# Write mode of the indirect DMA that scatters the main expert blocks' rows to DRAM

A Trainium2 kernel in raw Bass, reviewed for correctness before it was run.

## The reference

~~~python
import jax, jax.numpy as jnp
from jax import lax
import numpy as np
D_MODEL = 1024
BATCH = 1
SEQ = 1024
DEPTH = 1
DEC_BATCH = 1
DEC_SEQ = 64
PAST_LEN = 2048
CHUNK = 64
N_META = 16
EPS = 1e-6
D_POOL = D_MODEL // 2
POOL_WINDOWS = (2, 4, 8, 16)
N_POOL_GROUPS = len(POOL_WINDOWS)
POOL_GROUP_DIM = D_POOL // N_POOL_GROUPS
POOL_PAD = max(POOL_WINDOWS) - 1
GLA_HEADS = 4
GLA_DK = D_MODEL // 16
GLA_DV = D_MODEL // 8
D_QK = GLA_HEADS * GLA_DK
D_V = GLA_HEADS * GLA_DV
GATE_RANK = 16
GATE_TAU = 16.0
D_MIX = D_POOL + D_V
IN_SPLITS = (D_POOL, D_POOL + D_QK, D_POOL + 2 * D_QK, D_POOL + 2 * D_QK + D_V, D_POOL + 2 * D_QK + 2 * D_V)
D_IN = D_POOL + 2 * D_QK + 2 * D_V + GATE_RANK
N_GROUPS = 4
EXPERTS_PER_GROUP = 8
N_EXPERTS = N_GROUPS * EXPERTS_PER_GROUP
D_EXPERT = D_MODEL // 2
MOE_BLOCK = 128
kernel_name = 'hybrid_pool_gla_hiermoe_stream_step'
def rmsnorm(x, g):
    xf = x.astype(jnp.float32)
    y = xf * lax.rsqrt(jnp.mean(xf * xf, axis=-1, keepdims=True) + EPS)
    return y * g.astype(jnp.float32)
def pool_mix(u, prefix, n_valid_prefix, w_pool, pool_scale):
    B, L, _ = u.shape
    ext = jnp.concatenate([prefix.astype(u.dtype), u], axis=1)
    cs = jnp.cumsum(ext.astype(jnp.float32), axis=1)
    cs = jnp.pad(cs, ((0, 0), (1, 0), (0, 0)))
    t = jnp.arange(L)
    outs = []
    for g, w in enumerate(POOL_WINDOWS):
        sl = slice(g * POOL_GROUP_DIM, (g + 1) * POOL_GROUP_DIM)
        s = cs[:, POOL_PAD + 1:POOL_PAD + 1 + L, sl] - cs[:, POOL_PAD + 1 - w:POOL_PAD + 1 - w + L, sl]
        cnt = jnp.minimum(t + n_valid_prefix + 1, w).astype(jnp.float32)
        outs.append(s / cnt[None, :, None])
    pooled = jnp.concatenate(outs, axis=-1) - u.astype(jnp.float32)
    pooled = pooled.reshape(B, L, N_POOL_GROUPS, POOL_GROUP_DIM)
    y = jnp.einsum('blgc,gcd->blgd', pooled, w_pool.astype(jnp.float32)).reshape(B, L, D_POOL)
    return y * pool_scale.astype(jnp.float32), ext[:, -POOL_PAD:]
def gla_chunked(q, k, v, log_a, s0, chunk):
    B, L, H, DK = q.shape
    DV = v.shape[-1]
    N = L // chunk
    q = q.reshape(B, N, chunk, H, DK)
    k = k.reshape(B, N, chunk, H, DK)
    v = v.reshape(B, N, chunk, H, DV)
    b = jnp.cumsum(log_a.reshape(B, N, chunk, H, DK), axis=2)
    b_last = b[:, :, -1]
    q_i = q * jnp.exp(b)
    k_i = k * jnp.exp(-b)
    scores = jnp.einsum('bnchk,bnshk->bnhcs', q_i, k_i)
    mask = jnp.tril(jnp.ones((chunk, chunk), dtype=bool))
    scores = jnp.where(mask, scores, 0.0)
    o_intra = jnp.einsum('bnhcs,bnshv->bnchv', scores, v)
    k_dec = k * jnp.exp(b_last[:, :, None] - b)
    kv = jnp.einsum('bnchk,bnchv->bnhkv', k_dec, v)
    decay = jnp.exp(b_last)
    def step(S, inp):
        dec, kvn = inp
        return dec[..., None] * S + kvn, S
    s_fin, s_in = lax.scan(step, s0, (jnp.moveaxis(decay, 1, 0), jnp.moveaxis(kv, 1, 0)))
    s_in = jnp.moveaxis(s_in, 0, 1)
    o_inter = jnp.einsum('bnchk,bnhkv->bnchv', q_i, s_in)
    return (o_intra + o_inter).reshape(B, L, H, DV), s_fin
def token_mixer(xn, pool_prefix, n_valid_prefix, s0, chunk, lead_pad,
                w_in, w_gate_up, b_gate, w_pool, pool_scale, gla_norm, w_out):
    B, L, _ = xn.shape
    f32 = jnp.float32
    proj = xn @ w_in
    u, q, k, v, r, z = jnp.split(proj, IN_SPLITS, axis=-1)
    pool_y, pool_state = pool_mix(u, pool_prefix, n_valid_prefix, w_pool, pool_scale)
    log_a = jax.nn.log_sigmoid(z.astype(f32) @ w_gate_up.astype(f32) + b_gate.astype(f32)) / GATE_TAU
    qh = q.astype(f32).reshape(B, L, GLA_HEADS, GLA_DK) * (GLA_DK ** -0.5)
    kh = k.astype(f32).reshape(B, L, GLA_HEADS, GLA_DK)
    vh = v.astype(f32).reshape(B, L, GLA_HEADS, GLA_DV)
    ah = log_a.reshape(B, L, GLA_HEADS, GLA_DK)
    if lead_pad:
        padw = ((0, 0), (lead_pad, 0), (0, 0), (0, 0))
        qh, kh, vh, ah = jnp.pad(qh, padw), jnp.pad(kh, padw), jnp.pad(vh, padw), jnp.pad(ah, padw)
    o, s_new = gla_chunked(qh, kh, vh, ah, s0.astype(f32), chunk)
    o = o[:, lead_pad:]
    o = o * lax.rsqrt(jnp.mean(o * o, axis=-1, keepdims=True) + EPS) * gla_norm.astype(f32).reshape(GLA_HEADS, GLA_DV)
    o = o.reshape(B, L, D_V) * jax.nn.silu(r.astype(f32))
    mix = jnp.concatenate([pool_y, o], axis=-1).astype(xn.dtype) @ w_out
    return mix, pool_state, s_new
def hier_moe(x, w_rg, b_rg, w_re, b_re, w_eg, w_eu, w_ed):
    T, D = x.shape
    xf = x.astype(jnp.float32)
    p_group = jax.nn.softmax(xf @ w_rg.astype(jnp.float32) + b_rg.astype(jnp.float32), axis=-1)
    g = jnp.argmax(p_group, axis=-1)
    p_g = jnp.max(p_group, axis=-1, keepdims=True)
    le = (xf @ w_re.astype(jnp.float32) + b_re.astype(jnp.float32)).reshape(T, N_GROUPS, EXPERTS_PER_GROUP)
    le_sel = jnp.einsum('tge,tg->te', le, jax.nn.one_hot(g, N_GROUPS, dtype=jnp.float32))
    top_v, top_i = lax.top_k(jax.nn.softmax(le_sel, axis=-1), 2)
    gates = p_g * top_v / jnp.sum(top_v, axis=-1, keepdims=True)
    expert = g[:, None].astype(jnp.int32) * EXPERTS_PER_GROUP + top_i.astype(jnp.int32)
    A = 2 * T
    flat_e = expert.reshape(-1)
    flat_gate = gates.reshape(-1)
    order = jnp.argsort(flat_e)
    sorted_e = flat_e[order]
    counts = jnp.bincount(flat_e, length=N_EXPERTS)
    padded = (counts + MOE_BLOCK - 1) // MOE_BLOCK * MOE_BLOCK
    start = jnp.cumsum(counts) - counts
    ends = jnp.cumsum(padded)
    pstart = ends - padded
    dest = pstart[sorted_e] + jnp.arange(A) - start[sorted_e]
    R = (A + N_EXPERTS * (MOE_BLOCK - 1) + MOE_BLOCK - 1) // MOE_BLOCK * MOE_BLOCK
    NB = R // MOE_BLOCK
    slot_tok = jnp.full((R,), T, jnp.int32).at[dest].set((order // 2).astype(jnp.int32))
    slot_gate = jnp.zeros((R,), jnp.float32).at[dest].set(flat_gate[order])
    block_e = jnp.clip(jnp.searchsorted(ends, jnp.arange(NB) * MOE_BLOCK, side='right'), 0, N_EXPERTS - 1)
    x_pad = jnp.concatenate([x, jnp.zeros((1, D), x.dtype)], axis=0)
    xs = x_pad[slot_tok].reshape(NB, MOE_BLOCK, D)
    def expert_block(args):
        xb, e = args
        h = jax.nn.silu(xb @ w_eg[e]) * (xb @ w_eu[e])
        return h @ w_ed[e]
    ys = lax.map(expert_block, (xs, block_e)).reshape(R, D)
    ys = ys.astype(jnp.float32) * slot_gate[:, None]
    out = jax.ops.segment_sum(ys, slot_tok, num_segments=T + 1)[:T]
    return out.astype(x.dtype)
def encoder_layer(x, pool_prefix, n_valid_prefix, s0, chunk, lead_pad,
                  norm_mix, w_in, w_gate_up, b_gate, w_pool, pool_scale, gla_norm, w_out,
                  norm_ffn, w_rg, b_rg, w_re, b_re, w_eg, w_eu, w_ed):
    B, L, D = x.shape
    xn = rmsnorm(x, norm_mix).astype(x.dtype)
    mix, pool_state, s_new = token_mixer(xn, pool_prefix, n_valid_prefix, s0, chunk, lead_pad,
                                         w_in, w_gate_up, b_gate, w_pool, pool_scale, gla_norm, w_out)
    h = x + mix.astype(x.dtype)
    hn = rmsnorm(h, norm_ffn).astype(x.dtype).reshape(B * L, D)
    h = h + hier_moe(hn, w_rg, b_rg, w_re, b_re, w_eg, w_eu, w_ed).reshape(B, L, D)
    return h, pool_state, s_new
def setup_inputs(seed: int = 0) -> dict:
    key = jax.random.key(seed)
    ks = jax.random.split(key, 24)
    n = lambda i, shape: jax.random.normal(ks[i], shape, jnp.float32)
    return {
        'x_prompt': n(0, (BATCH, SEQ, D_MODEL)),
        'x_sample': n(1, (DEC_BATCH, DEC_SEQ, D_MODEL)),
        'state_pool': n(2, (DEPTH, DEC_BATCH, POOL_PAD, D_POOL)),
        'state_gla': n(3, (DEPTH, DEC_BATCH, GLA_HEADS, GLA_DK, GLA_DV)),
        'meta_tokens': n(4, (N_META, D_MODEL)),
        'norm_mix': 1.0 + 0.02 * n(5, (DEPTH, D_MODEL)),
        'w_in': n(6, (DEPTH, D_MODEL, D_IN)) * D_MODEL ** -0.5,
        'w_gate_up': n(7, (DEPTH, GATE_RANK, D_QK)) * GATE_RANK ** -0.5,
        'b_gate': 0.1 * n(8, (DEPTH, D_QK)),
        'w_pool': n(9, (DEPTH, N_POOL_GROUPS, POOL_GROUP_DIM, POOL_GROUP_DIM)) * POOL_GROUP_DIM ** -0.5,
        'pool_scale': 1.0 + 0.02 * n(10, (DEPTH, D_POOL)),
        'gla_norm': 1.0 + 0.02 * n(11, (DEPTH, D_V)),
        'w_out': n(12, (DEPTH, D_MIX, D_MODEL)) * D_MIX ** -0.5,
        'norm_ffn': 1.0 + 0.02 * n(13, (DEPTH, D_MODEL)),
        'w_router_group': n(14, (DEPTH, D_MODEL, N_GROUPS)) * D_MODEL ** -0.5,
        'b_router_group': 0.01 * n(15, (DEPTH, N_GROUPS)),
        'w_router_expert': n(16, (DEPTH, D_MODEL, N_EXPERTS)) * D_MODEL ** -0.5,
        'b_router_expert': 0.01 * n(17, (DEPTH, N_EXPERTS)),
        'w_expert_gate': n(18, (DEPTH, N_EXPERTS, D_MODEL, D_EXPERT)) * D_MODEL ** -0.5,
        'w_expert_up': n(19, (DEPTH, N_EXPERTS, D_MODEL, D_EXPERT)) * D_MODEL ** -0.5,
        'w_expert_down': n(20, (DEPTH, N_EXPERTS, D_EXPERT, D_MODEL)) * D_EXPERT ** -0.5,
        'norm_final': 1.0 + 0.02 * n(21, (D_MODEL,)),
    }
def reference(x_prompt, x_sample, state_pool, state_gla, meta_tokens, norm_mix, w_in, w_gate_up, b_gate,
              w_pool, pool_scale, gla_norm, w_out, norm_ffn, w_router_group, b_router_group,
              w_router_expert, b_router_expert, w_expert_gate, w_expert_up, w_expert_down, norm_final):
    B = x_prompt.shape[0]
    meta = jnp.broadcast_to(meta_tokens.astype(x_prompt.dtype)[None], (B, N_META, D_MODEL))
    hp = jnp.concatenate([meta, x_prompt], axis=1)
    hs = x_sample
    zero_pool = jnp.zeros((B, POOL_PAD, D_POOL), x_prompt.dtype)
    zero_gla = jnp.zeros((B, GLA_HEADS, GLA_DK, GLA_DV), jnp.float32)
    pool_p, gla_p, pool_s, gla_s = [], [], [], []
    for l in range(DEPTH):
        lw = (norm_mix[l], w_in[l], w_gate_up[l], b_gate[l], w_pool[l], pool_scale[l], gla_norm[l], w_out[l],
              norm_ffn[l], w_router_group[l], b_router_group[l], w_router_expert[l], b_router_expert[l],
              w_expert_gate[l], w_expert_up[l], w_expert_down[l])
        hp, sp, gp = encoder_layer(hp, zero_pool, 0, zero_gla, CHUNK, CHUNK - N_META, *lw)
        hs, ss, gs = encoder_layer(hs, state_pool[l], POOL_PAD, state_gla[l], hs.shape[1], 0, *lw)
        pool_p.append(sp)
        gla_p.append(gp)
        pool_s.append(ss)
        gla_s.append(gs)
    y_prompt = rmsnorm(hp[:, N_META:], norm_final).astype(x_prompt.dtype)
    y_sample = rmsnorm(hs, norm_final).astype(x_sample.dtype)
    return (y_prompt, y_sample, jnp.stack(pool_p), jnp.stack(gla_p), jnp.stack(pool_s), jnp.stack(gla_s))
_drawn_inputs = setup_inputs
def setup_inputs(seed=0):
    import zlib
    import numpy as np
    out = dict(_drawn_inputs(seed))
    spreads = {}
    factors = {'gla_norm': 8.667,
     'b_router_group': 64.0,
     'b_router_expert': 5.051,
     'norm_final': 7.523,
     'pool_scale': 5.149,
     'norm_ffn': 2.994}
    for name, (base, spread) in spreads.items():
        noise = np.random.default_rng([zlib.crc32(name.encode()), seed]).standard_normal(out[name].shape)
        drawn = base * np.exp(spread * noise) if base else spread * noise
        out[name] = __import__('jax').numpy.asarray(drawn.astype(out[name].dtype))
    for name, factor in factors.items():
        out[name] = (out[name] * factor).astype(out[name].dtype)
    return out
~~~

## The kernel before

This version passed the check below.

Parts that the change does not touch are left out, as marked.

~~~python
from contextlib import ExitStack
import concourse.bass as bass
from concourse import mybir
import numpy as np
F32 = mybir.dt.float32
BF16 = mybir.dt.bfloat16
I32 = mybir.dt.int32
ALU = mybir.AluOpType
ACT = mybir.ActivationFunctionType
AX = mybir.AxisListType
P = 128
D = 1024
KD = D // P
SEQ = 1024
SAMPLE = 64
CHUNK = 64
META = 16
PADS = CHUNK - META
TILES = (SAMPLE + PADS + META + SEQ) // P
EPS = 1e-6
D_POOL = D // 2
WINDOWS = (2, 4, 8, 16)
NG = len(WINDOWS)
HIST = max(WINDOWS) - 1
HEADS = 4
DK = D // 16
DV = D // 8
PAIRS = HEADS // 2
D_QK = HEADS * DK
D_V = HEADS * DV
RANK = 16
TAU = 16.0
D_IN = D_POOL + 2 * D_QK + 2 * D_V + RANK
U0, Q0, K0, V0, R0, Z0 = (0, D_POOL, D_POOL + D_QK, D_POOL + 2 * D_QK, D_POOL + 2 * D_QK + D_V, D_POOL + 2 * D_QK + 2 * D_V)
GROUPS = 4
PER_GROUP = 8
NE = GROUPS * PER_GROUP
FF = D // 2
KF = FF // P
NL = GROUPS + NE
BLOCK = 96
TOKENS = SAMPLE + META + SEQ
PICKS = 2
EXTRA_PER_E = (TOKENS - 1) // BLOCK
EXTRA = (PICKS * TOKENS - 1) // BLOCK
PICK_ROWS = PICKS * TILES * P
OUT_ROWS = [SAMPLE] + [P] * (TILES - 1)
NO_ROW = 4096
SPREAD = 16
RUN = BLOCK // SPREAD
BIG = 3.0e38
TG = 32
TGS = BLOCK // TG
OWN = 3 * D // 8
REST = D // 4
REST_AT = [(6, 0), (7, 0), (6, REST)]
assert TGS * TG == BLOCK == P - TG and 2 * OWN + REST == D
_WIDTHS = [("ident", P), ("keep", PAIRS * P), ("causal", P), ("before", P), ("count_fix", NG * META),
           ("iota_block", BLOCK), ("iota_e", NE), ("first_g", GROUPS), ("first_e", PER_GROUP), ("pick", PICKS),
           ("valid", 1), ("block_edge", EXTRA_PER_E), ("iota_x", EXTRA), ("edge_x", EXTRA)]
COL = {}
# ... lines 62 to 65 left out
N_CONST = _at
# ... lines 67 to 108 left out
def build(nc, x_all, state_pool, state_gla, norm_mix, w_in, w_gate_up, b_gate, w_pool, pool_scale, gla_norm, w_out,
          norm_ffn, w_router, b_router, w_eg, w_eu, w_ed, norm_final, const,
          y_prompt, y_sample, pool_prompt, gla_prompt, pool_sample, gla_sample):
    hn_dram = nc.dram_tensor("hn_rows", (PICK_ROWS, D), F32, kind="Internal").ap()
    y_dram = nc.dram_tensor("pick_rows", (PICK_ROWS, D), F32, kind="Internal").ap()
    with ExitStack() as ctx:
        def sb(name, shape, dt=F32):
            return ctx.enter_context(nc.sbuf_tensor(name, shape, dt))
        def sem(name):
            return ctx.enter_context(nc.semaphore(name))
        bank = [ctx.enter_context(nc.psum_tensor(f"bank{n}", [P, 512], F32)) for n in range(8)]
# ... lines 120 to 125 left out
        EW = KD * FF
# ... lines 127 to 190 left out
        M = sb("M", [P, PICKS, GROUPS, PER_GROUP])
        M_bf = sb("M_bf", [P, NE], BF16)
        M_tok = sb("M_tok", [P, PICKS, NE])
        R = sb("R", [P, NE])
        prod = sb("prod", [P, PICKS, NE])
        prod_e = sb("prod_e", [P, PICKS, NE])
        at_rank = sb("at_rank", [P, PICKS, BLOCK])
        counts = sb("counts", [P, NE])
        token = sb("token", [P, PICKS])
        rk = sb("rk", [P, PICKS])
        rank_all = sb("rank_all", [P, TILES, PICKS])
        e_all = sb("e_all", [P, TILES, PICKS])
        gate_all = sb("gate_all", [P, TILES, PICKS])
        idx_f = sb("idx_f", [BLOCK, NE])
        idx_i = sb("idx_i", [BLOCK, NE], I32)
        NP = TILES * PICKS
        free_work = gate_work[:, :, :, :].rearrange("p s a n -> p (s a n)")
        at = [0, NP * NE, NP * NE + EXTRA * NE]
        is_e = free_work[:, at[0]:at[1]].rearrange("p (n e) -> p n e", e=NE)
        own_x = free_work[:, at[1]:at[2]].rearrange("p (n e) -> p n e", e=NE)
        over = free_work[:, 0:NE * EXTRA_PER_E].rearrange("p (e n) -> p e n", e=NE)
        n_extra = sb("n_extra", [P, NE])
        upto = sb("upto", [P, NE])
        base_e = sb("base_e", [P, NE])
        slot_f = sb("slot_f", [P, NP])
        slot_t = sb("slot_t", [P, 2, NP])
        steer = sb("steer", [1, 1 + EXTRA], I32)
        x_of = sb("x_of", [P, EXTRA])
        v_spare = kz_v[:, :]
        spare = window_work[:, :, :, :].rearrange("p s g n -> p (s g n)")
        rows = [spare[0:BLOCK, 0:D], xs[0:BLOCK, :, :].rearrange("p k n -> p (k n)")]
        rowsT = [xnT[:, :, 0:BLOCK], hnT[:, :, 0:BLOCK]]
        sig = mixT[:, 0:3, :].rearrange("p k n -> p (k n)")
        gs = mixT[:, 3:6, :].rearrange("p k n -> p (k n)")
        hid = [osq[:, 0:3, :].rearrange("p k n -> p (k n)"), silu_r[:, 0:3, :].rearrange("p k n -> p (k n)")]
        ye = [v_spare[0:BLOCK, :], hs[0:BLOCK, :, :].rearrange("p k n -> p (k n)")]
        NH = KF * BLOCK
        assert NH <= 3 * P
        rows_idx = [sb(f"rows_idx{b}", [BLOCK, 1], I32) for b in range(2)]
        pick_idx = [sb(f"pick_idx{b}", [BLOCK, 1], I32) for b in range(2)]
        idx_xf = sb("idx_xf", [BLOCK, EXTRA])
        idx_xi = sb("idx_xi", [BLOCK, EXTRA], I32)
        x_lo = sb("x_lo", [P, EXTRA])
        x_hi = sb("x_hi", [P, EXTRA])
        x_at = sb("x_at", [P, 4])
        def lot(n):
            return arena[:, n * D:(n + 1) * D]
        y1 = [lot(2 * i) for i in range(TILES)]
        y2 = [lot(2 * i + 1) for i in range(TILES)]
        g_fin = lot(2 * TILES)
        fss = sb("fss", [P, TILES])
        names = ("""consts_in first_small_in small_in history_in x0_in x1_in x_rest_in w_z_in w_qk_in w_u_in w_r_in w_v_in
            w_out_in w_out_scaled hn_stored
            pe_xT pe_z pe_gate pe_qk pe_u pe_r pe_v pe_pool pe_kT pe_scores pe_kv pe_o pe_ones pe_wout pe_hT
            pe_router pe_rank pe_idx pe_hist_T pe_small_T
            setup_dve setup_pool w_up_zero z_ready qk_ready ge_ready eb_ready enb_ready edec_ready u_ready er_ready v_ready kz_ready
            osq_ready rs_ready xs_ready hs_ready rexp_ready
            xnT_ready ga_ready cum_ready dec_ready qi_ready ki_ready kdec_ready sums_ready pooled_ready silu_ready
            mixp_ready mixo_ready h_added hnT_ready logits_ready routes_ready onehot_ready sc_ready sB_ready sA_ready idx_added
            u_kept s_sample_ready pool_out_ready outs_stored idx_ready slots_ready
            parted dve_front dve_back dve_back_o dve_rank dve_once dve_moe dve_fin act_front act_back act_once act_fin history_kept pool_steps
            pe_eT pe_g pe_u2 pe_d sig_ready hid_ready eT_ready ye_ready row_idx_ready
            x_tab_dve x_tab_pe x_idx_ready x_w x_rows x_pe x_dve x_act x_stored x_pool pick_idx_ready
            fin_ready frstd_ready g_fin_in""").split()
        s = {n: sem(n) for n in names}
        g_in = [sem(f"g_in{b}") for b in range(2)]
        u_in = [sem(f"u_in{b}") for b in range(2)]
        d_in = [sem(f"d_in{b}") for b in range(2)]
        rows_in = [sem(f"rows_in{b}") for b in range(2)]
        ye_stored = [sem(f"ye_stored{b}") for b in range(2)]
        y_in = [sem(f"y_in{i}") for i in range(TILES)]
        out_ready = [sem(f"out_ready{i}") for i in range(TILES)]
        w_in_v = w_in.rearrange("(p k) n -> p k n", k=KD)
        ZQ = 4
        ZC = P // ZQ
        SMALL, FIRST_SMALL = 11 + ZQ, 3 + ZQ
        TABLE_STEPS = 10
        X_STEPS = 6
        YE_STEPS = 2 + TGS
        block = ctx.enter_context(nc.Block())
        @block.sync
        def _(sp):
            x_tiles = x_all.rearrange("(t p) n -> p t n", p=P)
            sp.dma_start(h_all[:, 0, :], x_tiles[:, 0, :]).then_inc(s["x0_in"], 16)
            sp.dma_start(cst[:, :], const).then_inc(s["consts_in"], 16)
            small = [
                (g_mix[:, :], norm_mix.rearrange("(p k) -> p k", k=KD)),
                (g_ffn[:, :], norm_ffn.rearrange("(p k) -> p k", k=KD)),
                (b_gate_sb[:, :], b_gate.rearrange("(g p) -> p g", p=P)),
                *[(w_up_sb[q * ZC + ZC - RANK:(q + 1) * ZC, :], w_gate_up) for q in range(ZQ)],
                (pool_in, state_pool),
                (sA[:, 0, :], state_gla[0:2].rearrange("h k v -> (h k) v")),
                (sA[:, 1, :], state_gla[2:4].rearrange("h k v -> (h k) v")),
                (mix_scale[:, 0:NG], pool_scale.rearrange("(g p) -> p g", p=P)),
                (mix_scale[:, NG:], gla_norm.rearrange("(g p) -> p g", p=P)),
                (w_pool_sb[:, :, :], w_pool.rearrange("g c d -> c g d")),
                (w_r_sb[:, :, :], w_router.rearrange("(p k) n -> p k n", k=KD)),
                (b_r_sb[:, :], b_router.partition_broadcast(P)),
            ]
            assert len(small) == SMALL
            def load_w_in(name, a, b):
                sp.dma_start(w_in_sb[:, :, a:b], w_in_v[:, :, a:b]).then_inc(s[name], 16)
            with nc.allow_non_contiguous_dma("vectors of a few elements per partition"):
                sp.wait_ge(s["w_up_zero"], 1)
                for out, src in small[:FIRST_SMALL]:
                    sp.dma_start(out, src).then_inc(s["first_small_in"], 16)
                load_w_in("w_z_in", D_IN - ZC, D_IN)
                load_w_in("w_qk_in", Q0, V0)
                load_w_in("w_u_in", U0, Q0)
                for out, src in small[FIRST_SMALL:]:
                    sp.dma_start(out, src).then_inc(s["small_in"], 16)
                load_w_in("w_r_in", R0, D_IN - ZC)
                sp.dma_start(h_all[:, 1, :], x_tiles[:, 1, :]).then_inc(s["x1_in"], 16)
                load_w_in("w_v_in", V0, R0)
            sp.dma_start(w_out_sb, w_out.rearrange("(k p) n -> p k n", p=P)).then_inc(s["w_out_in"], 16)
            sp.dma_start(h_all[:, 2:, :], x_tiles[:, 2:, :]).then_inc(s["x_rest_in"], 16)
            sp.wait_ge(s["s_sample_ready"], 1)
            with nc.allow_non_contiguous_dma("state of the sample"):
                for p in range(PAIRS):
                    sp.dma_start(gla_sample[2 * p:2 * p + 2].rearrange("h k v -> (h k) v"), s_sample[:, p, :]).then_inc(s["outs_stored"], 16)
            def load_weights(t, b):
                e = 2 * t + b
                sp.dma_start(wg[b], w_eg[bass.ds(e * D, D), :].rearrange("(p k) n -> p k n", k=KD)).then_inc(g_in[b], 16)
                if isinstance(t, int) and b == 1:
                    sp.wait_ge(s["pe_wout"], TILES)
                if not isinstance(t, int):
                    sp.wait_ge(s["pe_u2"], 2 * (e - 1))
                sp.dma_start(wu[b], w_eu[bass.ds(e * D, D), :].rearrange("(p k) n -> p k n", k=KD)).then_inc(u_in[b], 16)
                if not isinstance(t, int):
                    sp.wait_ge(s["pe_d"], e - 1)
                sp.dma_start(wd[b], w_ed[bass.ds(e * FF, FF), :].rearrange("(k p) n -> p k n", p=P)).then_inc(d_in[b], 16)
            sp.wait_ge(s["pe_v"], TILES)
            load_weights(0, 0)
            load_weights(0, 1)
            sp.wait_ge(s["sA_ready"], TILES)
            for p in range(PAIRS):
                sp.dma_start(gla_prompt[2 * p:2 * p + 2].rearrange("h k v -> (h k) v"), sA[:, p, :]).then_inc(s["outs_stored"], 16)
            sp.wait_ge(s["pool_out_ready"], 2)
            sp.dma_start(pool_sample, pool_out[0]).then_inc(s["outs_stored"], 16)
            sp.dma_start(pool_prompt, pool_out[1]).then_inc(s["outs_stored"], 16)
            with sp.Fori(1, NE // 2) as t:
                for b in range(2):
                    sp.wait_ge(s["pe_g"], 2 * t + b - 1)
                    load_weights(t, b)
            sp.wait_ge(s["slots_ready"], 1)
            n_x = sp.value_load(steer[0:1, 0:1], min_val=0, max_val=EXTRA)
            sp.wait_ge(s["pe_d"], NE)
            with sp.If(n_x > 0):
                with sp.Fori(0, EXTRA) as n:
                    with sp.If(n < n_x):
                        e = sp.value_load(steer[0:1, bass.ds(n + 1, 1)], min_val=0, max_val=NE - 1)
                        sp.dma_start(wg[0], w_eg[bass.ds(e * D, D), :].rearrange("(p k) n -> p k n", k=KD)).then_inc(s["x_w"], 16)
                        sp.dma_start(wu[0], w_eu[bass.ds(e * D, D), :].rearrange("(p k) n -> p k n", k=KD)).then_inc(s["x_w"], 16)
                        sp.dma_start(wd[0], w_ed[bass.ds(e * FF, FF), :].rearrange("(k p) n -> p k n", p=P)).then_inc(s["x_w"], 16)
                        wait_parted(sp, s["x_stored"], 16 * n + 16, s["parted"])
            sp.dma_start(g_fin, norm_final.partition_broadcast(P)).then_inc(s["g_fin_in"], 16)
            for b in range(2):
                sp.wait_ge(ye_stored[b], 16 * (NE // 2))
            for i in range(TILES):
                for k, y in ((0, y1[i]), (1, y2[i])):
                    at_row = (k * TILES + i) * P
                    sp.dma_start(y[0:OUT_ROWS[i], :], y_dram[at_row:at_row + OUT_ROWS[i], :]).then_inc(y_in[i], 16)
            for i in range(TILES):
                sp.wait_ge(out_ready[i], 1)
                if i == 0:
                    sp.dma_start(y_sample, y2[i][0:SAMPLE, :]).then_inc(s["outs_stored"], 16)
                else:
                    sp.dma_start(y_prompt[(i - 1) * P:i * P, :], y2[i]).then_inc(s["outs_stored"], 16)
            sp.wait_ge(s["outs_stored"], 16 * (2 * PAIRS + 2 + TILES))
        @block.gpsimd
        def _(pool):
            pool.memset(w_up_sb[:, :], 0.0).then_inc(s["w_up_zero"], 1)
            pool.memset(sc[:, :, :], 0.0).then_inc(s["setup_pool"], 1)
            pool.memset(sB[:, :, :], 0.0).then_inc(s["setup_pool"], 1)
            pool.memset(sum2[:, :, 0:1], 0.0).then_inc(s["setup_pool"], 1)
            def windows(i, first=False):
                pool.wait_ge(s["u_ready"], i + 1)
                w = HIST + P
                g = s["pool_steps"]
                nc.gpsimd.tensor_tensor(sum2[:, :, 1:w], u_ext[:, :, 1:w], u_ext[:, :, 0:w - 1], ALU.add).then_inc(g, 1)
                pool.wait_ge(g, 3 * i + 1)
                nc.gpsimd.tensor_tensor(sum4[:, 1:, 3:w], sum2[:, 1:, 3:w], sum2[:, 1:, 1:w - 2], ALU.add).then_inc(g, 1)
                pool.wait_ge(g, 3 * i + 2)
                nc.gpsimd.tensor_tensor(sum2[:, 2:, 7:w], sum4[:, 2:, 7:w], sum4[:, 2:, 3:w - 4], ALU.add).then_inc(g, 1)
                pool.wait_ge(g, 3 * i + 3)
                nc.gpsimd.tensor_tensor(sum4[:, 3:, 15:w], sum2[:, 3:, 15:w], sum2[:, 3:, 7:w - 8], ALU.add).then_inc(s["sums_ready"], 1)
            pool.wait_ge(s["history_in"], 1)
            windows(0)
            with pool.Fori(1, TILES) as i:
                windows(i)
            pool.wait_ge(s["idx_ready"], 1)
            pool.wait_ge(s["hn_stored"], 16 * PICKS * TILES)
            def gather(t, b):
                e = 2 * t + b
                nc.gpsimd.tensor_copy(rows_idx[b][:, :], idx_i[:, bass.ds(e, 1)]).then_inc(s["row_idx_ready"], 1)
                wait_parted(pool, s["row_idx_ready"], e + 1, s["parted"])
                nc.gpsimd.indirect_dma_start(rows[b], None, hn_dram, bass.IndirectOffsetOnAxis(ap=rows_idx[b][:, :], axis=0),
                                             bounds_check=PICK_ROWS - 1, oob_is_err=False).then_inc(rows_in[b], 16)
            def scatter(t, b, first=False):
                e = 2 * t + b
                if not first:
                    wait_parted(pool, ye_stored[b], 16 * t, s["parted"])
                nc.gpsimd.tensor_copy(pick_idx[b][:, :], idx_i[:, bass.ds(e, 1)]).then_inc(s["pick_idx_ready"], 1)
                wait_parted(pool, s["pick_idx_ready"], e + 1, s["parted"])
                wait_parted(pool, s["ye_ready"], YE_STEPS * (e + 1), s["parted"])
                nc.gpsimd.indirect_dma_start(y_dram, bass.IndirectOffsetOnAxis(ap=pick_idx[b][:, :], axis=0), ye[b], None,
                                             bounds_check=PICK_ROWS - 1, oob_is_err=False).then_inc(ye_stored[b], 16)
            gather(0, 0)
            gather(0, 1)
            pool.wait_ge(s["pe_eT"], 1)
            gather(1, 0)
            pool.wait_ge(s["pe_eT"], 2)
            gather(1, 1)
            scatter(0, 0, first=True)
            scatter(0, 1, first=True)
            with pool.Fori(2, NE // 2) as t:
                for b in range(2):
                    wait_parted(pool, s["pe_eT"], 2 * t + b - 1, s["parted"])
                    gather(t, b)
                    scatter(t - 1, b)
            for b in range(2):
                scatter(NE // 2 - 1, b)
            pool.wait_ge(s["slots_ready"], 1)
            n_x = pool.value_load(steer[0:1, 0:1], min_val=0, max_val=EXTRA)
            pool.wait_ge(s["x_idx_ready"], 1)
            pool.wait_ge(s["pe_eT"], NE)
            with pool.If(n_x > 0):
                with pool.Fori(0, EXTRA) as n:
                    with pool.If(n < n_x):
                        nc.gpsimd.tensor_copy(rows_idx[0][:, :], idx_xi[:, bass.ds(n, 1)]).then_inc(s["x_pool"], 1)
                        wait_parted(pool, s["x_pool"], n + 1, s["parted"])
                        nc.gpsimd.indirect_dma_start(rows[0], None, hn_dram, bass.IndirectOffsetOnAxis(ap=rows_idx[0][:, :], axis=0),
                                                     bounds_check=PICK_ROWS - 1, oob_is_err=False).then_inc(s["x_rows"], 16)
                        wait_parted(pool, s["x_act"], (1 + YE_STEPS) * (n + 1), s["parted"])
                        nc.gpsimd.indirect_dma_start(y_dram, bass.IndirectOffsetOnAxis(ap=rows_idx[0][:, :], axis=0), ye[0], None,
                                                     bounds_check=PICK_ROWS - 1, oob_is_err=False).then_inc(s["x_stored"], 16)
                        wait_parted(pool, s["x_stored"], 16 * n + 16, s["parted"])
        @block.scalar
        def _(act):
            A = nc.scalar.activation
            front = Steps(act, s["act_front"])
            back = Steps(act, s["act_back"])
            once = Steps(act, s["act_once"])
            final = Steps(act, s["act_fin"])
            def rstd(steps, x, squares, out):
                steps.then(A(squares, x, ACT.Square, scale=D ** -0.5, accum_out=out))
                steps.then(A(out, out, ACT.Ln, bias=eps[:, 0:1]))
                steps(A(out, out, ACT.Exp, scale=-0.5))
                wait_parted(act, steps.sem, steps.base + steps.n, s["parted"])
            def x_scale(steps, i, first=False):
                x = h_all[:, bass.ds(i, 1), :]
                if not first:
                    wait_parted(act, s["pe_xT"], 2 * i, s["parted"])
                rstd(steps, x.rearrange("p a n -> p (a n)"), xs[:, :, :].rearrange("p k n -> p (k n)"), xss[:, 0:1])
                A(xs[:, :, :], x.rearrange("t a (p k) -> t (a k) p", k=KD), ACT.Copy, scale=xss[:, 0:1]).then_inc(s["xs_ready"], 1)
            def scale_w_out(a, b):
                for k in range(a, b):
                    A(w_out_sb[:, k, :], w_out_sb[:, k, :], ACT.Copy, scale=mix_scale[:, k:k + 1]).then_inc(s["w_out_scaled"], 1)
            def front_z(i, first=False):
                act.wait_ge(s["pe_z"], i + 1)
                if not first:
                    act.wait_ge(s["pe_gate"], i)
                A(z_sb[:, :], bank[3][:, 0:P], ACT.Copy).then_inc(s["z_ready"], 1)
            def front_gates(i, first=False):
                act.wait_ge(s["pe_qk"], i + 1)
                if not first:
                    act.wait_ge(s["kdec_ready"], i)
                A(qk[:, :, :, :].rearrange("p a b n -> p (a b n)"), bank[2][:, :], ACT.Copy).then_inc(s["qk_ready"], 1)
                act.wait_ge(s["ga_ready"], i + 1)
                front.then(A(ge[:, :, :], ga[:, :, :], ACT.Exp, scale=-1.0))
                A(ge[:, :, :], ge[:, :, :], ACT.Ln, bias=1.0).then_inc(s["ge_ready"], 1)
                act.wait_ge(s["cum_ready"], i + 1)
                A(eb[:, :, :].rearrange("p a n -> p (a n)"), cum[:, :], ACT.Exp, scale=1.0 / TAU).then_inc(s["eb_ready"], 1)
                A(enb[:, :, :].rearrange("p a n -> p (a n)"), cum[:, :], ACT.Exp, scale=-1.0 / TAU).then_inc(s["enb_ready"], 1)
                act.wait_ge(s["dec_ready"], i + 1)
                A(dec[:, :], dec[:, :], ACT.Exp, scale=1.0 / TAU).then_inc(s["edec_ready"], 1)
            def front_u(i, first=False):
                if not first:
                    act.wait_ge(s["pooled_ready"], i)
                    act.wait_ge(s["u_kept"], 1)
                    A(u_ext[:, :, 0:HIST], u_ext[:, :, P:P + HIST], ACT.Copy).then_inc(s["history_kept"], 1)
                    act.wait_ge(s["history_kept"], i)
                act.wait_ge(s["pe_u"], i + 1)
                A(u_ext[:, :, HIST:HIST + P], bank[4][:, :].rearrange("p (g n) -> p g n", g=NG), ACT.Copy).then_inc(s["u_ready"], 1)
            def front_r(i, first=False):
                act.wait_ge(s["pe_r"], i + 1)
                if not first:
                    act.wait_ge(s["mixo_ready"], i)
                A(er[:, :, :].rearrange("p h n -> p (h n)"), bank[5][:, :], ACT.Exp, scale=-1.0).then_inc(s["er_ready"], 1)
            def front_pool(i, first=False):
                act.wait_ge(s["pe_pool"], i + 1)
                if not first:
                    act.wait_ge(s["pe_wout"], i)
                A(mixT[:, 0:NG, :].rearrange("p g n -> p (g n)"), bank[4][:, :], ACT.Copy).then_inc(s["mixp_ready"], 1)
            def front_end(i, first=False):
                act.wait_ge(s["pe_v"], i + 1)
                if not first:
                    act.wait_ge(s["pe_o"], i)
                A(v_sb[:, :], bank[6][:, :], ACT.Copy).then_inc(s["v_ready"], 1)
                act.wait_ge(s["pe_kT"], i + 1)
                A(kz[:, :], bank[2][:, 0:PAIRS * P], ACT.Copy).then_inc(s["kz_ready"], 1)
                act.wait_ge(s["pe_o"], i + 1)
                if not first:
                    act.wait_ge(s["pe_ones"], i)
                for r in range(2):
                    A(osq[:, r::2, :], o_of(r), ACT.Square).then_inc(s["osq_ready"], 1)
            def back_h(j, first=False):
                act.wait_ge(s["h_added"], j + 1)
                if not first:
                    act.wait_ge(s["pe_hT"], 2 * j)
                    wait_parted(act, s["hn_stored"], 16 * PICKS * j, s["parted"])
                h = h_all[:, bass.ds(j, 1), :]
                rstd(back, h.rearrange("p a n -> p (a n)"), hs[:, :, :].rearrange("p k n -> p (k n)"), hss[:, 0:1])
                A(hs[:, :, :], h.rearrange("t a (p k) -> t (a k) p", k=KD), ACT.Copy, scale=hss[:, 0:1]).then_inc(s["hs_ready"], 1)
                act.wait_ge(s["hs_ready"], j + 1)
                for k in range(PICKS):
                    act.dma_start(hn_dram[bass.ds(k * TILES * P + j * P, P), :], hs[:, :, :].rearrange("p k n -> p (k n)")).then_inc(s["hn_stored"], 16)
            def back_o(j):
                act.wait_ge(s["pe_ones"], j + 1)
                flat = rs[:, :, :].rearrange("p h n -> p (h n)")
                back.then(A(flat, bank[5][:, :], ACT.Ln, bias=eps[:, 0:1]))
                A(flat, flat, ACT.Exp, scale=-0.5).then_inc(s["rs_ready"], 1)
            def back_router(j):
                act.wait_ge(s["logits_ready"], j + 1)
                A(eG[:, :], dG[:, :], ACT.Exp, accum_out=rt[:, 8:9]).then_inc(s["rexp_ready"], 1)
                A(rt[:, 9:10], rt[:, 7:8], ACT.Exp).then_inc(s["rexp_ready"], 1)
            def body(i, first=False, last=False, second=False):
                front.begin(i)
                front_z(i, first)
                if not first:
                    back.begin(i - 1)
                    back_o(i - 1)
                if second:
                    scale_w_out(2, KD - 1)
                if not (first or second):
                    back_router(i - 2)
                front_gates(i, first)
                if second:
                    scale_w_out(KD - 1, KD)
                front_u(i, first)
                if first:
                    act.wait_ge(s["x1_in"], 16)
                if second:
                    act.wait_ge(s["x_rest_in"], 16)
                if not last:
                    x_scale(front, i + 1)
                front_r(i, first)
                front_pool(i, first)
                if not first:
                    back_h(i - 1, second)
                    back.end()
                front_end(i, first)
                if not last:
                    front.end()
            nc.scalar.preload_act_table_set("natural_log_exp_and_others")
            act.wait_ge(s["x0_in"], 16)
            act.wait_ge(s["setup_dve"], 4)
            x_scale(once, 0, True)
            body(0, first=True)
            act.wait_ge(s["w_out_in"], 16)
            act.wait_ge(s["small_in"], 16 * (SMALL - FIRST_SMALL))
            scale_w_out(0, 2)
            body(1, second=True)
            with act.Fori(2, TILES - 1) as i:
                body(i)
            body(TILES - 1, last=True)
            back.begin(TILES - 1)
            back_o(TILES - 1)
            back_router(TILES - 2)
            back_h(TILES - 1)
            back_router(TILES - 1)
            def expert(t, b, first=False):
                e = 2 * t + b
                act.wait_ge(s["pe_g"], e + 1)
                if not (first and b == 0):
                    act.wait_ge(s["hid_ready"], 2 * e)
                A(sig[:, 0:NH], bank[2 + b][:, 0:NH], ACT.Exp, scale=-1.0).then_inc(s["sig_ready"], 1)
                act.wait_ge(s["pe_d"], e + 1)
                if not first:
                    act.wait_ge(ye_stored[b], 16 * t)
                for half in range(2):
                    A(ye[b][:, half * OWN:(half + 1) * OWN], bank[6 + half][0:BLOCK, 0:OWN], ACT.Copy).then_inc(s["ye_ready"], 1)
                for g, (n, c) in enumerate(REST_AT):
                    A(ye[b][g * TG:(g + 1) * TG, 2 * OWN:D], bank[n][BLOCK:P, c:c + REST], ACT.Copy).then_inc(s["ye_ready"], 1)
            act.wait_ge(s["hn_stored"], 16 * PICKS * TILES)
            expert(0, 0, True)
            expert(0, 1, True)
            with act.Fori(1, NE // 2) as t:
                expert(t, 0)
                expert(t, 1)
            act.wait_ge(s["slots_ready"], 1)
            n_x = act.value_load(steer[0:1, 0:1], min_val=0, max_val=EXTRA)
            act.wait_ge(s["hid_ready"], 2 * NE)
            act.wait_ge(ye_stored[0], 16 * (NE // 2))
            with act.If(n_x > 0):
                with act.Fori(0, EXTRA) as n:
                    with act.If(n < n_x):
                        act.wait_ge(s["x_pe"], 4 * n + 2)
                        A(sig[:, 0:NH], bank[2][:, 0:NH], ACT.Exp, scale=-1.0).then_inc(s["x_act"], 1)
                        act.wait_ge(s["x_pe"], 4 * n + 4)
                        for half in range(2):
                            A(ye[0][:, half * OWN:(half + 1) * OWN], bank[6 + half][0:BLOCK, 0:OWN], ACT.Copy).then_inc(s["x_act"], 1)
                        for g, (m, c) in enumerate(REST_AT):
                            A(ye[0][g * TG:(g + 1) * TG, 2 * OWN:D], bank[m][BLOCK:P, c:c + REST], ACT.Copy).then_inc(s["x_act"], 1)
                        wait_parted(act, s["x_stored"], 16 * n + 16, s["parted"])
            for i in range(TILES):
# ... lines 597 to 602 left out
        def _(dve):
            V = nc.vector
# ... lines 605 to 710 left out
            def back_h(j):
                dve.wait_ge(s["pe_wout"], j + 1)
                h = h_all[:, bass.ds(j, 1), :].rearrange("p a n -> p (a n)")
                back(V.tensor_tensor(h[:, 0:512], bank[0][:, :], h[:, 0:512], ALU.add))
                V.tensor_tensor(h[:, 512:D], bank[1][:, :], h[:, 512:D], ALU.add).then_inc(s["h_added"], 1)
# ... lines 716 to 751 left out
            def back_weights(j):
                dve.wait_ge(s["rexp_ready"], 2 * j + 2)
                rank.then(V.tensor_scalar(rt[:, 4:5], rt[:, 9:10], 1.0, rt[:, 8:9], ALU.add, ALU.mult))
                rank.then(V.reciprocal(rt[:, 5:6], rt[:, 4:5]))
                gates = gate_all[:, bass.ds(j, 1), :].rearrange("p a k -> p (a k)")
                rank(V.tensor_copy(gates[:, 0:1], rt[:, 5:6]))
                rank(V.tensor_tensor(gates[:, 1:2], rt[:, 5:6], rt[:, 9:10], ALU.mult))
            def back_rank(j, first=False):
# ... lines 760 to 765 left out
                rank.then(V.tensor_reduce(rk[:, :], prod[:, :, :], AX.X, ALU.add))
                rank(V.tensor_copy(rank_all[:, bass.ds(j, 1), :].rearrange("p a k -> p (a k)"), rk[:, :]))
                rank(V.tensor_reduce(e_all[:, bass.ds(j, 1), :].rearrange("p a k -> p (a k)"), prod_e[:, :, :], AX.X, ALU.add))
                if not first:
                    dve.wait_ge(s["pe_idx"], j)
# ... lines 771 to 904 left out
            def table(n, k):
                xt.begin(n)
                st = xt.then
                st(V.tensor_scalar(x_at[:, 0:1], slot_f[:, bass.ds(n, 1)], float(-NE * BLOCK), None, ALU.add))
                st(V.tensor_scalar(x_lo[:, :], con("edge_x"), x_at[:, 0:1], None, ALU.is_le))
                st(V.tensor_scalar(x_hi[:, :], con("edge_x"), float(BLOCK), x_at[:, 0:1], ALU.add, ALU.is_gt))
# ... lines 911 to 969 left out
        def _(pe):
# ... lines 971 to 1174 left out
            STRIPS = 2
            SW = P // STRIPS
            HALVES = (range(0, KF // 2), range(KF // 2, KF))
# ... lines 1178 to 1258 left out
def kernel(**inputs):
# ... lines 1260 to 1264 left out
    data = {
        "x_all": np.concatenate([a["x_sample"][0], pads, a["meta_tokens"], a["x_prompt"][0]], axis=0),
        "state_pool": a["state_pool"][0, 0],
        "state_gla": a["state_gla"][0, 0],
# ... lines 1269 to 1276 left out
        "norm_ffn": a["norm_ffn"][0],
        "w_router": np.concatenate([a["w_router_group"][0], a["w_router_expert"][0]], axis=1),
        "b_router": np.concatenate([a["b_router_group"][0], a["b_router_expert"][0]], axis=0),
        "w_eg": a["w_expert_gate"][0].reshape(NE * D, FF),
        "w_eu": a["w_expert_up"][0].reshape(NE * D, FF),
# ... lines 1282 to 1286 left out
    for name, v in data.items():
        v = np.ascontiguousarray(v)
        arrays[f"in_{name}"] = v
        args.append(nc.dram_tensor(f"in_{name}", v.shape, F32, kind="ExternalInput").ap())
# ... lines 1291 to 1293 left out
    for name, shape, _ in outs:
        args.append(nc.dram_tensor(f"out_{name}", shape, F32, kind="ExternalOutput").ap())
# ... lines 1296 to 1299 left out
~~~

## The change

The scatter of each expert's 96 output rows into `y_dram` becomes an accumulating indirect DMA, by passing `compute_op=ALU.add`. Each row is added into the row of its (pick, token) pair instead of replacing it. The index lists, the bounds check that drops empty slots, and the semaphore protocol around the scatter stay as they were. The overflow blocks at the end keep their plain scatter.

~~~diff
--- before.py
+++ after.py
@@ -392,9 +392,9 @@
                     wait_parted(pool, ye_stored[b], 16 * t, s["parted"])
                 nc.gpsimd.tensor_copy(pick_idx[b][:, :], idx_i[:, bass.ds(e, 1)]).then_inc(s["pick_idx_ready"], 1)
                 wait_parted(pool, s["pick_idx_ready"], e + 1, s["parted"])
                 wait_parted(pool, s["ye_ready"], YE_STEPS * (e + 1), s["parted"])
-                nc.gpsimd.indirect_dma_start(y_dram, bass.IndirectOffsetOnAxis(ap=pick_idx[b][:, :], axis=0), ye[b], None,
+                nc.gpsimd.indirect_dma_start(y_dram, bass.IndirectOffsetOnAxis(ap=pick_idx[b][:, :], axis=0), ye[b], None, compute_op=ALU.add,
                                              bounds_check=PICK_ROWS - 1, oob_is_err=False).then_inc(ye_stored[b], 16)
             gather(0, 0)
             gather(0, 1)
             pool.wait_ge(s["pe_eT"], 1)
~~~

## The check

The check is the build for the chip, then a run in the instruction-level simulator with its race detector on. The run must end, and the outputs must be finite and agree with the reference within bounds. The ways it can end:

A. it passes
B. a data race: two accesses to the same memory (SBUF, PSUM or DRAM) that nothing orders, a PSUM bank conflict among them
C. a semaphore race: a wait that different increments can meet, or an increment or clear that is not ordered with a wait and can change what the wait sees
D. deadlock or hang: instructions wait on each other for ever, whether the build finds the cycle, the simulator stops, or the run times out
E. NaN or inf turns up in an output or on the way
F. wrong values: finite, but they differ from the reference by more than the check allows
G. a read of memory that was never written or still holds another tile's data, or an access out of bounds
H. the build refuses the kernel: no space, an operand or instruction that the hardware rules do not allow, or a check of the builder such as low-precision accumulation
I. the chip stops the program with an error

## The review, before the run

**What changes in the data flow.** A plain scatter only writes its destination. With `compute_op=ALU.add` the DMA reads each destination row, adds, and writes it back. So `y_dram` must now hold defined values, in fact zero, before the first scatter.

**Who writes `y_dram` (least trusted place).**
- It is declared `nc.dram_tensor("pick_rows", (PICK_ROWS, D), F32, kind="Internal")`, so nothing is passed in for it.
- In the code shown it is written only by the changed scatter and by the overflow scatter that ends in `s["x_stored"]`.
- GpSimd's opening memsets cover `w_up_sb`, `sc`, `sB` and `sum2[:, :, 0:1]`, all on chip.
- SP's stores go to the six outputs, and ACT's shown DMA stores go to `hn_dram`. No semaphore in `names` suggests a zero fill.
- Both uses of the tensor assumed overwriting, so no zero fill was needed before.

**Numbers.**
- `TILES` = 9 and `PICK_ROWS` = 2304. Valid tokens are 1104, giving 2208 picks, about 69 per expert against `BLOCK` = 96.
- Most picks therefore go through the 32 changed scatters. Only ranks of 96 and above use the plain overflow scatter.
- The first scatter, `scatter(0, 0, first=True)`, already computes unwritten + `ye[0]`. Unwritten memory is NaN in the simulator, so the row becomes NaN.
- SP then loads `y_dram[at_row:at_row + OUT_ROWS[i], :]` into `y1`/`y2`. These feed the gated sum, the final norm and both y outputs. A NaN in either pick spoils the whole token.
- If the simulator does not stop at the DMA, it meets the NaN there. On a chip the rows would add to whatever HBM held.

**Duplicates and lost additions.** One (pick, token) pair goes to one slot of one expert, so rows are disjoint within a DMA and across experts. Empty slots carry `NO_ROW` = 4096, above `PICK_ROWS - 1` = 2303, and are dropped with `oob_is_err=False`. No row is added twice, so zeroed memory would have given the old result.

**Ordering between scatters.** `scatter(t, 0)` and `scatter(t, 1)` use separate semaphores and can be in flight together. The old plain writes overlapped in the same way and passed. The new reads touch only the same disjoint rows. A detector that treats an accumulate's read as covering the whole tensor could complain, which leaves B some weight.

**Source and index reuse.**
- `ye[b]` is refilled by ACT only after `act.wait_ge(ye_stored[b], 16 * t)`.
- `pick_idx[b]` is rewritten only after `wait_parted(pool, ye_stored[b], 16 * t, ...)`.
- Both are safe, since the full increment still marks completion.

**Counts.** `YE_STEPS` = 2 + 3 = 5, matching two OWN copies and three REST copies per expert. Each `ye_stored[b]` gets 16 scatters: one peeled, 14 in `Fori(2, NE // 2)`, one at the end. That totals 256 and meets `16 * (NE // 2)`. No wait changes, so no hang.

**Legality.** The Trainium skill's "DMA: Bandwidth & Descriptors" ties per-element accumulate to SWDGE and lists indirect accumulate-add scatter as an existing form. This DMA is issued from GpSimd with f32 on both sides. A 1024-element row is under the 2048-element CCE limit given there. A build refusal is unlikely.

**Gather side.** `hn_dram` is fully written before gathers, by `pool.wait_ge(s["hn_stored"], 16 * PICKS * TILES)`. It is untouched.

**Result.** The accumulate has no initial value. The cause is a read of unwritten DRAM, and the symptom most likely reported is NaN, because unwritten memory is represented that way. G is the close alternative if the read itself is named.

Chances: A 5%, B 10%, C 1%, D 1%, E 53%, F 4%, G 20%, H 5%, I 1%.

Forecast: E.

## The result

The version produced NaN or inf.

~~~text
NonfiniteError: pick_rows has 65536 nan elements, 100%
~~~

## Why

**The fault.** The changed line in `scatter` now passes `compute_op=ALU.add`:

`nc.gpsimd.indirect_dma_start(y_dram, bass.IndirectOffsetOnAxis(ap=pick_idx[b][:, :], axis=0), ye[b], None, compute_op=ALU.add,`

An accumulating DMA takes its destination as an operand. The destination is `y_dram`, declared as `nc.dram_tensor("pick_rows", (PICK_ROWS, D), F32, kind="Internal")`. It is no input, and no line shown fills it before the scatters. In the earlier version each row's first access was a plain write, so its prior contents did not matter.

**From the line to the message.**
1. Memory never written is NaN in the simulator, so every row of `pick_rows` starts as NaN.
2. Each of the 32 main scatters adds an expert's rows to the rows named in `pick_idx[b]`. NaN plus a finite value is NaN, so the rows stay NaN.
3. After waiting on `ye_stored[b]`, SP loads `y_dram[at_row:at_row + OUT_ROWS[i], :]` into `y1` and `y2`.

The count in the message fits step 3. `OUT_ROWS[0]` is `SAMPLE` = 64 and D is 1024, and 64 × 1024 = 65536. A scatter has a source of 96 × 1024 = 98304 elements, and the loads with i ≥ 1 cover 128 × 1024 = 131072. The report therefore most likely comes from a load with i = 0. Code order puts the k = 0 load first, rows 0 to 63.

The 100% also fits. Of the writers shown, only the overflow scatter, which is still plain, could have replaced a NaN row with finite values. If ranks are given out in token order, the 64 sample tokens come first. A token's two picks go to different experts, so no expert gets more than 64 of them, below `BLOCK` = 96. None of these rows would reach an overflow block. The rank code is partly left out, so this is an inference.

**The repair.** None is shown. The smallest is to remove `compute_op=ALU.add`. That restores the earlier version, which passed the check. It is a cure: each (pick, token) row is written by one slot only, so there is nothing to accumulate and a plain write gives the whole result.

If accumulation is wanted, `y_dram` must be filled with zeros first. That is 2304 × 1024 floats, and GpSimd must wait on the completion semaphore of the fill before the first scatter. This is not run.

The index lists, the `YE_STEPS` and `ye_stored` counts, the bounds check and the gathers have nothing to do with the fault.

**Not settled.** The message names a tensor and a count, not an instruction. A scatter with exactly 64 valid rows would give the same number. Whether the simulator checks the destination operand of an accumulating DMA is also not shown. Nor does this run show whether the race detector would accept overlapping accumulates into one zeroed tensor all the way to the end.

## On a chip

Yes, it would do harm unless that memory happened to hold zeros: the skill page on DMA says that an accumulate reads its destination and writes back the initial value plus the addend, so each row that a main scatter adds into would carry whatever HBM held before. No line shown clears `y_dram`, and nothing shown says what that memory holds at the start, so the errors could be finite and could vary. No chip run is shown.

## The review in hindsight

The review named the cause and the letter. The deciding step was to list every writer of `y_dram` and note that "both uses of the tensor assumed overwriting, so no zero fill was needed before". It then drew the consequence: the first scatter "already computes unwritten + `ye[0]`".

It left open whether the simulator stops at the DMA or at SP's load, and quoted that load. Multiplying out `OUT_ROWS[0]` × D would have given the 65536 of the message.

Its chain through the gated sum and the final norm played no part in the report, since the message names `pick_rows` itself and not an output.

It gave 20% to G, a read of unwritten memory. That is the same event under another name, and the tool reported it as NaN.

## What to carry to other kernels

When a write is turned into an accumulate, the destination becomes an input: find the line that gives it a defined start value, and the wait that orders that line before the first accumulate. A scratch DRAM tensor that was only ever overwritten usually has neither. If each destination row is written once, as here, a plain write already gives the result and accumulation adds a dependence on old contents. When a message says 100%, its non-finite count can be divided by the row length to narrow down which access it may describe.
